# Low halves of the last feed-forward's down weights built by ScalarE and an accumulating GpSimd DMA instead of VectorE

A Trainium2 kernel in raw Bass, reviewed for correctness before it was run.

## The reference

~~~python
import jax, jax.numpy as jnp
from jax import lax
import numpy as np
D_MODEL = 1024
BATCH = 1
SEQ = 512
DEPTH = 1
HEAD_DIM = 64
ROPE_DIM = HEAD_DIM // 4
ROPE_THETA = 500000.0
NORM_EPS = 1e-6
D_FF = 2816
NSA_HEADS = 8
NSA_KV_GROUPS = 2
NSA_HPG = NSA_HEADS // NSA_KV_GROUPS
CMP_BLOCK = 32
CMP_STRIDE = 16
CMP_HIDDEN = 2 * HEAD_DIM
SLC_BLOCK = 64
SLC_TOPN = 16
WIN = 512
Q_BLOCK = 128
FORCE = 1e9
DIL_PAIRS = ((128, 1), (512, 4), (2048, 16))
DIL_GROUPS = len(DIL_PAIRS)
DIL_HEADS = 4
DIL_BLOCK = 128
NSA_Q = NSA_HEADS * HEAD_DIM
NSA_KV = NSA_KV_GROUPS * HEAD_DIM
DIL_W = DIL_HEADS * HEAD_DIM
IN_SIZES = (NSA_Q, 6 * NSA_KV, 3 * NSA_HEADS, 3 * DIL_GROUPS * DIL_W, 2 * D_MODEL)
N_IN = sum(IN_SIZES)
NEG = -1e30
kernel_name = "hybrid_nsa_dilated_macaron_block"
def rmsnorm(x, g):
    x32 = x.astype(jnp.float32)
    y = x32 * lax.rsqrt(jnp.mean(x32 * x32, axis=-1, keepdims=True) + NORM_EPS) * g.astype(jnp.float32)
    return y.astype(x.dtype)
def swiglu(h, w_in, w_out):
    u, v = jnp.split(h @ w_in, 2, axis=-1)
    return (jax.nn.silu(u) * v) @ w_out
def rope_tables(positions):
    inv = jnp.power(ROPE_THETA, -jnp.arange(0, ROPE_DIM, 2, dtype=jnp.float32) / ROPE_DIM)
    ang = positions.astype(jnp.float32)[..., None] * inv
    return jnp.cos(ang), jnp.sin(ang)
def rope_partial(x, cos, sin):
    shp = cos.shape[:2] + (1,) * (x.ndim - 3) + cos.shape[-1:]
    c = cos.reshape(shp).astype(x.dtype)
    s = sin.reshape(shp).astype(x.dtype)
    half = ROPE_DIM // 2
    x1, x2, xp = x[..., :half], x[..., half:ROPE_DIM], x[..., ROPE_DIM:]
    return jnp.concatenate([x1 * c - x2 * s, x2 * c + x1 * s, xp], axis=-1)
def masked_softmax_stats(s, mask):
    s = s.astype(jnp.float32)
    m = jnp.max(jnp.where(mask, s, NEG), axis=-1, keepdims=True)
    e = jnp.exp(jnp.where(mask, s - m, NEG))
    d = jnp.sum(e, axis=-1, keepdims=True)
    return e / jnp.where(d > 0, d, 1.0), m, d
def compress(tok, pos, w1, w2):
    B, T, G, dh = tok.shape
    seg = tok.reshape(B, T // CMP_STRIDE, CMP_STRIDE, G, dh)
    blocks = jnp.concatenate([seg[:, :-1], seg[:, 1:]], axis=2) + pos[None, None, :, None, :]
    n_cmp = blocks.shape[1]
    flat = blocks.transpose(0, 1, 3, 2, 4).reshape(B, n_cmp, G, CMP_BLOCK * dh)
    return jax.nn.silu(flat @ w1) @ w2
def slc_map(n_cmp, n_slc):
    i = np.arange(n_cmp)[:, None]
    j = np.arange(n_slc)[None, :]
    lo = np.maximum(i * CMP_STRIDE, j * SLC_BLOCK)
    hi = np.minimum(i * CMP_STRIDE + CMP_BLOCK, (j + 1) * SLC_BLOCK)
    return (np.maximum(hi - lo, 0) / CMP_BLOCK).astype(np.float32)
def nsa_attention(q, q_rope, kc, vc, ks, vs, kw, vw, gates):
    B, T, G, Hg, dh = q.shape
    n_cmp = kc.shape[1]
    n_slc = T // SLC_BLOCK
    n_sel = min(SLC_TOPN, n_slc)
    scale = HEAD_DIM ** -0.5
    cmap = jnp.asarray(slc_map(n_cmp, n_slc))
    cmp_end = jnp.arange(n_cmp) * CMP_STRIDE + CMP_BLOCK - 1
    blk = jnp.arange(n_slc)
    ks_blk = ks.reshape(B, n_slc, SLC_BLOCK, G, dh).transpose(0, 3, 1, 2, 4)
    vs_blk = vs.reshape(B, n_slc, SLC_BLOCK, G, dh).transpose(0, 3, 1, 2, 4)
    kw_p = jnp.pad(kw, ((0, 0), (WIN, 0), (0, 0), (0, 0)))
    vw_p = jnp.pad(vw, ((0, 0), (WIN, 0), (0, 0), (0, 0)))
    bi = jnp.arange(B)[:, None, None, None]
    gi = jnp.arange(G)[None, :, None, None]
    def block(c):
        t0 = c * Q_BLOCK
        t = t0 + jnp.arange(Q_BLOCK)
        qc = lax.dynamic_slice_in_dim(q, t0, Q_BLOCK, axis=1)
        qr = lax.dynamic_slice_in_dim(q_rope, t0, Q_BLOCK, axis=1)
        gc = lax.dynamic_slice_in_dim(gates, t0, Q_BLOCK, axis=1)
        s = jnp.einsum('bqghd,bngd->bghqn', qc, kc) * scale
        p_c, _, _ = masked_softmax_stats(s, cmp_end[None, :] <= t[:, None])
        o_c = jnp.einsum('bghqn,bngd->bqghd', p_c.astype(vc.dtype), vc)
        imp = jnp.einsum('bghqn,nj->bgqj', p_c, cmap)
        cur = (t // SLC_BLOCK)[:, None]
        valid = blk[None, :] <= cur
        forced = (blk[None, :] == 0) | (blk[None, :] == cur) | (blk[None, :] == cur - 1)
        imp = jnp.where(forced, FORCE, jnp.where(valid, imp, -FORCE))
        top_val, idx = lax.top_k(imp, n_sel)
        sel_ok = top_val > -0.5 * FORCE
        kg = ks_blk[bi, gi, idx]
        vg = vs_blk[bi, gi, idx]
        s = jnp.einsum('bqghd,bgqnkd->bghqnk', qr, kg) * scale
        kpos = idx[..., None] * SLC_BLOCK + jnp.arange(SLC_BLOCK)
        mask_s = sel_ok[..., None] & (kpos <= t[None, None, :, None, None])
        p_s, _, _ = masked_softmax_stats(s.reshape(B, G, Hg, Q_BLOCK, n_sel * SLC_BLOCK),
                                         mask_s.reshape(B, G, 1, Q_BLOCK, n_sel * SLC_BLOCK))
        p_s = p_s.reshape(B, G, Hg, Q_BLOCK, n_sel, SLC_BLOCK)
        o_s = jnp.einsum('bghqnk,bgqnkd->bqghd', p_s.astype(vg.dtype), vg)
        kwc = lax.dynamic_slice_in_dim(kw_p, t0, Q_BLOCK + WIN, axis=1)
        vwc = lax.dynamic_slice_in_dim(vw_p, t0, Q_BLOCK + WIN, axis=1)
        s = jnp.einsum('bqghd,bkgd->bghqk', qr, kwc) * scale
        kp = t0 - WIN + jnp.arange(Q_BLOCK + WIN)
        diff = t[:, None] - kp[None, :]
        p_w, _, _ = masked_softmax_stats(s, (diff >= 0) & (diff < WIN) & (kp[None, :] >= 0))
        o_w = jnp.einsum('bghqk,bkgd->bqghd', p_w.astype(vwc.dtype), vwc)
        return gc[..., 0:1] * o_c + gc[..., 1:2] * o_s + gc[..., 2:3] * o_w
    out = lax.map(block, jnp.arange(T // Q_BLOCK))
    return out.transpose(1, 0, 2, 3, 4, 5).reshape(B, T, G * Hg * dh)
def dilated_group(q, k, v, dilation, span):
    B, T, H, dh = q.shape
    L = T // dilation
    Lp = -(-L // DIL_BLOCK) * DIL_BLOCK
    nb = Lp // DIL_BLOCK
    scale = HEAD_DIM ** -0.5
    def to_sub(a):
        a = a.reshape(B, L, dilation, H, dh).transpose(0, 2, 3, 1, 4)
        return jnp.pad(a, ((0, 0), (0, 0), (0, 0), (0, Lp - L), (0, 0)))
    def with_prev(a):
        a = jnp.pad(a, ((0, 0), (0, 0), (0, 0), (DIL_BLOCK, 0), (0, 0)))
        a = a.reshape(B, dilation, H, nb + 1, DIL_BLOCK, dh)
        return jnp.concatenate([a[:, :, :, :-1], a[:, :, :, 1:]], axis=4)
    qb = to_sub(q).reshape(B, dilation, H, nb, DIL_BLOCK, dh)
    kb = with_prev(to_sub(k))
    vb = with_prev(to_sub(v))
    s = jnp.einsum('brhnqd,brhnkd->brhnqk', qb, kb) * scale
    qi = jnp.arange(nb)[:, None] * DIL_BLOCK + jnp.arange(DIL_BLOCK)[None, :]
    kj = jnp.arange(nb)[:, None] * DIL_BLOCK - DIL_BLOCK + jnp.arange(2 * DIL_BLOCK)[None, :]
    diff = qi[:, :, None] - kj[:, None, :]
    mask = (diff >= 0) & (diff <= span) & (kj[:, None, :] >= 0)
    p, m, d = masked_softmax_stats(s, mask)
    o = jnp.einsum('brhnqk,brhnkd->brhnqd', p.astype(vb.dtype), vb)
    o = o.reshape(B, dilation, H, Lp, dh)[:, :, :, :L].transpose(0, 3, 1, 2, 4).reshape(B, T, H, dh)
    lse = (m + jnp.log(d))[..., 0].reshape(B, dilation, H, Lp)[..., :L]
    lse = lse.transpose(0, 3, 1, 2).reshape(B, T, H)
    return o, lse
def hybrid_mixer(h, cos, sin, w_in, cmp_pos, cmp_w1, cmp_w2, w_branch_nsa, w_branch_dil, w_out):
    B, T, _ = h.shape
    G, Hg, dh = NSA_KV_GROUPS, NSA_HPG, HEAD_DIM
    cuts = np.cumsum(IN_SIZES)[:-1].tolist()
    q_n, kv_n, g_n, qkv_d, g_m = jnp.split(h @ w_in, cuts, axis=-1)
    q_n = q_n.reshape(B, T, NSA_HEADS, dh)
    q_r = rope_partial(q_n, cos, sin).reshape(B, T, G, Hg, dh)
    q_n = q_n.reshape(B, T, G, Hg, dh)
    kv_n = kv_n.reshape(B, T, 6, G, dh)
    kc = compress(kv_n[:, :, 0], cmp_pos[0], cmp_w1[0], cmp_w2[0])
    vc = compress(kv_n[:, :, 1], cmp_pos[1], cmp_w1[1], cmp_w2[1])
    ks = rope_partial(kv_n[:, :, 2], cos, sin)
    kw = rope_partial(kv_n[:, :, 4], cos, sin)
    gates = jax.nn.sigmoid(g_n.astype(jnp.float32)).astype(h.dtype).reshape(B, T, G, Hg, 3)
    y_nsa = nsa_attention(q_n, q_r, kc, vc, ks, kv_n[:, :, 3], kw, kv_n[:, :, 5], gates)
    qkv_d = qkv_d.reshape(B, T, 3, DIL_GROUPS, DIL_HEADS, dh)
    q_d = rope_partial(qkv_d[:, :, 0], cos, sin)
    k_d = rope_partial(qkv_d[:, :, 1], cos, sin)
    outs, lses = [], []
    for gidx, (window, dil) in enumerate(DIL_PAIRS):
        o, lse = dilated_group(q_d[:, :, gidx], k_d[:, :, gidx], qkv_d[:, :, 2, gidx], dil, window // dil)
        outs.append(o)
        lses.append(lse)
    alpha = jax.nn.softmax(jnp.stack(lses, axis=2), axis=2).astype(h.dtype)
    y_dil = jnp.sum(alpha[..., None] * jnp.stack(outs, axis=2), axis=2).reshape(B, T, DIL_W)
    g_m = jax.nn.sigmoid(g_m.astype(jnp.float32)).astype(h.dtype).reshape(B, T, 2, D_MODEL)
    merged = g_m[:, :, 0] * (y_nsa @ w_branch_nsa) + g_m[:, :, 1] * (y_dil @ w_branch_dil)
    return merged @ w_out
def setup_inputs(seed: int = 0) -> dict:
    key = jax.random.key(seed)
    ks = jax.random.split(key, 20)
    f32 = jnp.float32
    def w(k, shape, fan_in):
        return jax.random.normal(k, shape, f32) * fan_in ** -0.5
    def gain(k, shape):
        return 1.0 + 0.02 * jax.random.normal(k, shape, f32)
    x = jax.random.normal(ks[0], (BATCH, SEQ, D_MODEL), f32)
    offset = jax.random.randint(ks[1], (BATCH, 1), 0, 4096, dtype=jnp.int32)
    positions = (offset + jnp.arange(SEQ, dtype=jnp.int32)[None, :]).astype(jnp.int32)
    return {
        "x": x,
        "positions": positions,
        "norm_ffn1": gain(ks[2], (DEPTH, D_MODEL)),
        "ffn1_w_in": w(ks[3], (DEPTH, D_MODEL, 2 * D_FF), D_MODEL),
        "ffn1_w_out": w(ks[4], (DEPTH, D_FF, D_MODEL), D_FF),
        "norm_mix": gain(ks[5], (DEPTH, D_MODEL)),
        "w_in": w(ks[6], (DEPTH, D_MODEL, N_IN), D_MODEL),
        "cmp_pos": 0.02 * jax.random.normal(ks[7], (DEPTH, 2, CMP_BLOCK, HEAD_DIM), f32),
        "cmp_w1": w(ks[8], (DEPTH, 2, CMP_BLOCK * HEAD_DIM, CMP_HIDDEN), CMP_BLOCK * HEAD_DIM),
        "cmp_w2": w(ks[9], (DEPTH, 2, CMP_HIDDEN, HEAD_DIM), CMP_HIDDEN),
        "w_branch_nsa": w(ks[10], (DEPTH, NSA_Q, D_MODEL), NSA_Q),
        "w_branch_dil": w(ks[11], (DEPTH, DIL_W, D_MODEL), DIL_W),
        "w_out": w(ks[12], (DEPTH, D_MODEL, D_MODEL), D_MODEL),
        "norm_ffn2": gain(ks[13], (DEPTH, D_MODEL)),
        "ffn2_w_in": w(ks[14], (DEPTH, D_MODEL, 2 * D_FF), D_MODEL),
        "ffn2_w_out": w(ks[15], (DEPTH, D_FF, D_MODEL), D_FF),
        "norm_final": gain(ks[16], (D_MODEL,)),
    }
def reference(x, positions, norm_ffn1, ffn1_w_in, ffn1_w_out, norm_mix, w_in, cmp_pos, cmp_w1, cmp_w2,
              w_branch_nsa, w_branch_dil, w_out, norm_ffn2, ffn2_w_in, ffn2_w_out, norm_final):
    cos, sin = rope_tables(positions)
    for l in range(DEPTH):
        x = x + 0.5 * swiglu(rmsnorm(x, norm_ffn1[l]), ffn1_w_in[l], ffn1_w_out[l])
        x = x + hybrid_mixer(rmsnorm(x, norm_mix[l]), cos, sin, w_in[l], cmp_pos[l], cmp_w1[l], cmp_w2[l],
                             w_branch_nsa[l], w_branch_dil[l], w_out[l])
        x = x + 0.5 * swiglu(rmsnorm(x, norm_ffn2[l]), ffn2_w_in[l], ffn2_w_out[l])
    return rmsnorm(x, norm_final)
_drawn_inputs = setup_inputs
def setup_inputs(seed=0):
    import zlib
    import numpy as np
    out = dict(_drawn_inputs(seed))
    spreads = {}
    factors = {'norm_ffn1': 6.455,
     'norm_mix': 8.0,
     'cmp_pos': 37.616,
     'norm_ffn2': 18.692,
     'norm_final': 8.163}
    for name, (base, spread) in spreads.items():
        noise = np.random.default_rng([zlib.crc32(name.encode()), seed]).standard_normal(out[name].shape)
        drawn = base * np.exp(spread * noise) if base else spread * noise
        out[name] = __import__('jax').numpy.asarray(drawn.astype(out[name].dtype))
    for name, factor in factors.items():
        out[name] = (out[name] * factor).astype(out[name].dtype)
    return out
~~~

## The kernel before

This version passed the check below.

Parts that the change does not touch are left out, as marked.

~~~python
from contextlib import ExitStack
import numpy as np
import concourse.bass as bass
from concourse import mybir
ALU = mybir.AluOpType
ACT = mybir.ActivationFunctionType
AX = mybir.AxisListType
F32 = mybir.dt.float32
F32R = mybir.dt.float32r
BF16 = mybir.dt.bfloat16
I32 = mybir.dt.int32
P = 128
T = 512
D = 1024
FF = 2816
TT = T // P
KD = D // P
FT = FF // P
HALF = FT // 2
DH = 64
HPG = 4
NCMP = 31
NC = 32
KCOL = 512
GCOL = KCOL + 6 * P
DCOL = GCOL + 24
DW = 3 * 256
MCOL = DCOL + 3 * DW
SCALE = DH ** -0.5
EPS = 1e-6
BIG = 2.0 ** 100
FAR = 3.0e38
THETA = 500000.0
TWO_PI = (6.28125, 0.0019350051879882812, 3.0199159819e-07)
MAGIC = 12582912.0
CLS = 4
NEAR = 2 * P
BAND = NEAR + CLS - 1
CAUSAL = 4 * P
CMPCOL = CAUSAL + P
BANDCOL = CMPCOL + P + NEAR
FARCOL = BANDCOL + BAND
MASKS = FARCOL + BAND
SLOT = 16 * P
NG = 24
VCOL = 2 * P + NG
# ... lines 47 to 71 left out
def build(nc, x, positions, norm_ffn1, ffn1_w_in, ffn1_w_out, norm_mix, w_in, cmp_pos, cmp_w1, cmp_w2,
# ... lines 73 to 75 left out
    with outer:
        def sem(name):
            return outer.enter_context(nc.semaphore(name))
        def sb(name, shape, dt=F32, scope=outer):
            return scope.enter_context(nc.sbuf_tensor(name, shape, dt))
# ... lines 81 to 142 left out
        ps = outer.enter_context(nc.psum_tensor("ps", [P, 8, T], F32))
# ... lines 144 to 146 left out
        MU = []
# ... lines 148 to 151 left out
        U_CTOK = columns([KCOL, KCOL + P], P)
        U_K = columns([KCOL + 2 * P, KCOL + 4 * P], P)
        MU.append((KD * VCOL, [((0, KD, VCOL), win[:, :, at:at + c], 0, to)
                               for at, c, to in ((KCOL + 3 * P, P, 0), (KCOL + 5 * P, P, P), (GCOL, NG, 2 * P))], True))
        U_V = len(MU) - 1
        U_Q = []
# ... lines 158 to 162 left out
        U_VD = [columns([DCOL + 2 * DW + g * 256, DCOL + 2 * DW + g * 256 + P], P) for g in range(3)]
# ... lines 164 to 167 left out
        U_QK = [[(heads_swapped if g else lambda cols: columns(cols, P))(
# ... lines 169 to 171 left out
        U_GM, U_BR = {}, {}
# ... lines 173 to 181 left out
                                 ((1024, 2, 256), dil_w[:, :, cs])], True))
            U_BR[mm] = len(MU) - 1
            gate_unit(2 * mm + 3)
        wo = ktiles(w_out[0])
        U_WO = []
        for mm in range(KD // 2):
            cs = slice(mm * 256, mm * 256 + 256)
            MU.append((SLOT, [((h * 1024, 4, 256), wo[:, 4 * h:4 * h + 4, cs]) for h in range(2)], True))
            U_WO.append(len(MU) - 1)
        FU, FU2 = FT + 2 * KD, FT + FT // 2
        MIX0 = FU
        FFN2 = MIX0 + len(MU)
        N_UNITS = FFN2 + FU2
        landed_at = []
        total = [0, 0]
        for j in range(N_UNITS):
            n = len(MU[j - MIX0][1]) if MIX0 <= j < FFN2 else 2
            total[j % 2] += 16 * n
            landed_at.append(total[j % 2])
        landed = [sem("weights_landed_0"), sem("weights_landed_1")]
        hi_ready = sem("weight_hi_ready")
        lo_ready = sem("weight_lo_ready")
        part_landed = [sem(f"first_unit_part_landed_{h}") for h in range(3)]
        part_hi = sem("first_unit_part_hi_ready")
        part_lo = sem("first_unit_part_lo_ready")
        gate_hi = sem("second_unit_gate_hi_ready")
        gate_lo = sem("second_unit_gate_lo_ready")
        gain_landed = sem("first_gain_landed")
        more_gains = sem("other_gains_in_psum")
        cleared = sem("warm_up_operands_cleared")
        w1_landed = sem("cmp_w1_landed")
        hidden_psum = sem("cmp_hidden_in_psum")
        const_landed = sem("const_landed")
        vec_landed = sem("gains_and_cmp_pos_landed")
        x_landed = [sem(f"x_features_landed_{h}") for h in range(3)]
        gains_psum = sem("gains_in_psum")
        gains_ready = sem("gains_ready")
        pos_landed = sem("positions_landed")
        small_landed = sem("mixer_constants_landed")
        tokens_landed = sem("shifted_tokens_landed")
        out_landed = sem("out_landed")
        xt_psum = sem("x_transposed_in_psum")
        x_new = sem("residual_ready")
# ... lines 225 to 285 left out
        ITEMS = []
# ... lines 287 to 289 left out
        N_NSA = len(ITEMS)
        LAST_OF = [ITEMS.index(("nsa", hh, 1, (TT - 1,))) for hh in range(HPG)]
# ... lines 292 to 300 left out
        def ends_pair(n):
            if n < N_NSA:
                return LAST_OF.index(n) if n in LAST_OF else None
            return HPG + (n - N_NSA) // CLS if (n - N_NSA) % CLS == CLS - 1 else None
        Q_ROPE, Q_RAW, KS, KW = 0, 4, 8, 9
        QD = [10, 0]
        KDS = [13, 4]
        CH = [("t", U_CTOK, 0, "tok0"), ("t", U_CTOK, 1, "tok1"), ("t", U_K, 0, "ks"), ("t", U_K, 1, "kw")]
# ... lines 309 to 313 left out
        N_CH2 = len(CH)
        CH += [("t", U_QK[1][g], i, f"{'qk'[i]}d1{g}") for g in range(3) for i in range(2)]
        N_CH3 = len(CH)
        CH += [("t", U_GM[m], i, f"gm{2 * m + i}") for m in range(2) for i in range(2)]
        slot_of = {"tok0": 10, "tok1": 11, "ks": KS, "kw": KW}
        slot_of |= {f"q{i}": Q_RAW + i for i in range(4)}
        slot_of |= {f"{'qk'[i]}d{hp}{g}": (QD, KDS)[i][hp] + g for i in range(2) for hp in range(2) for g in range(3)}
        roped_slot = {n: (Q_ROPE + int(n[1]) if n[0] == "q" and len(n) == 2 else s)
                      for n, s in slot_of.items() if not n.startswith("tok")}
        ROPED = [c for c, ch in enumerate(CH) if ch[3] in roped_slot]
        last_chunk = {}
        for c, ch in enumerate(CH):
            last_chunk[ch[1]] = c
        def final_view(tt):
            return w_raw[:, tt // 2, (tt % 2) * D:(tt % 2) * D + D]
        def final_bank(tt):
            return (4, 6, 0, 2)[tt]
        def tile_of(t, m):
            return t[:, bass.ds(m, 1), :].rearrange("p a t -> p (a t)")
        def before_in_slot(j):
            return j - 2
        def release(j):
            if j < MIX0:
                return ffn_sems[0]["unit_done"], j + 1
            if j >= FFN2:
                return ffn_sems[1]["unit_done"], j - FFN2 + 1
            u = j - MIX0
            if u in last_chunk:
                return proj_psum, last_chunk[u] + 1
            for m, unit in U_GM.items():
                if u == unit:
                    return gm_psum, m - 1
            for m2, unit in U_BR.items():
                if u == unit:
                    return br_psum, 2 * m2 + 2
            return wo_psum, 2 * U_WO.index(u) + 2
        def width_of(j):
            if MIX0 <= j < FFN2:
                return MU[j - MIX0][0]
            return SLOT if j < FT or j >= FFN2 else HALF * P
        def ends_unit(c):
            return last_chunk[CH[c][1]] == c
        def chunks(a, b):
            return [("chunk", c) for c in range(a, b)]
        N_PRE = N_CH1 + 1
        C_V, C_Q = 4, 8
        STEPS = [("first_chunks",), ("chunk", 2, (0, KD // 2)), ("rstd",), ("chunk", 2, (KD // 2, KD)),
# ... lines 361 to 367 left out
        PIECES = [piece for c in range(N_PRE, len(CH)) for piece in pieces_of(c)]
        N_QKV = sum(c < N_CH3 for c, _, _ in PIECES)
        WHOLE = (10, 12, 16, 20, 22)
# ... lines 371 to 384 left out
        SPLITS = {0: CH[C_Q + 3][1] + 2}
# ... lines 386 to 389 left out
        LATE = 2
# ... lines 391 to 405 left out
        def probs_t_of(n):
            return probs_t[:, n % 2, :]
        def wait_probs_t_free(eng, n):
            if n >= 2:
                eng.wait_ge(pv_psum, n - 1)
        def splits_y(n):
            return n - N_NSA - 2 if 0 <= n - N_NSA - 2 < 5 else None
# ... lines 413 to 416 left out
        block = outer.enter_context(nc.Block())
        def load(sp, j, s, pieces):
            for piece in pieces:
                (at, k, c), src = piece[0], piece[1]
                p0 = piece[2] if len(piece) > 2 else 0
                rows = src.shape[0]
                dst = w_raw[p0:p0 + rows, s, at:at + k * c].rearrange("p (k c) -> p k c", k=k)
                if len(piece) > 3:
                    dst = dst[:, :, piece[3]:piece[3] + src.shape[2]]
                sp.dma_start(dst, src).then_inc(landed[s], 16)
        def sync_ffn(sp, base, wi, wd, before=None):
            wi, wd = ktiles(wi[0]), ktiles(wd[0])
            k0 = base
            def up(i, s, wait):
                f = 2 * i + s
                if wait:
                    sp.wait_ge(lo_ready, k0 + f - 1)
                load(sp, None, (base + s) % 2,
                     [((0, KD, P), wi[:, :, bass.ds(f * P, P)]), ((KD * P, KD, P), wi[:, :, bass.ds(f * P + FF, P)])])
            if before:
                before()
            for s in range(1 if before else 0, 2):
                up(0, s, base > 0)
            with sp.Fori(1, FT // 2) as i:
                for s in range(2):
                    up(i, s, True)
            if base:
                for d in range(FT // 2):
                    sp.wait_ge(lo_ready, k0 + FT + d - 1)
                    load(sp, None, (base + FT + d) % 2,
                         [((i * D, 1, D), wd[:, 2 * d + i:2 * d + i + 1, :]) for i in range(2)])
                return
            with sp.Fori(0, KD) as m:
                for s in range(2):
                    sp.wait_ge(lo_ready, k0 + FT + 2 * m + s - 1)
                    load(sp, None, (base + s) % 2,
                         [((0, 6, P), wd[:, s * HALF:s * HALF + 6, bass.ds(m * P, P)]),
                          ((6 * P, 5, P), wd[:, s * HALF + 6:(s + 1) * HALF, bass.ds(m * P, P)])])
        def first_part(t, h):
            return t[:, 0, 0:SLOT].rearrange("p (i k c) -> p i k c", i=2, k=KD)[:, :, 2 * h:2 * h + 2, :]
        def load_first(eng, h):
            wi = ktiles(ffn1_w_in[0])
            for i in range(2):
                eng.dma_start(first_part(w_raw, h)[:, i],
                              wi[:, 2 * h:2 * h + 2, i * FF:i * FF + P]).then_inc(part_landed[h] if h < 3 else landed[0], 16)
        def second_gate(t):
            return t[:, 1, 0:KD * P]
        def x_bank(m):
            return ps[:, 2 + m if m < 6 else m - 4, :]
        @block.sync
        def _(sp):
            xv = x[0].rearrange("(t p) d -> p t d", p=P)
            def load_x(part, m0, m1, n):
                for tt in range(0, TT, n):
                    sp.dma_start(x_nat[:, tt:tt + n, m0 * P:m1 * P], xv[:, tt:tt + n, m0 * P:m1 * P]).then_inc(
                        x_landed[part], 16)
            def first_loads():
                load_first(sp, 0)
                load_x(0, 0, 2, 2)
                load_first(sp, 1)
                load_x(1, 2, 4, 2)
                load_first(sp, 2)
# ... lines 479 to 481 left out
            for u, (_, pieces, _) in enumerate(MU):
                j = MIX0 + u
                sp.wait_ge(lo_ready, j - 1)
                load(sp, j, j % 2, pieces)
                if u == U_Q[0]:
                    sp.wait_ge(proj_read, 2)
                    for kv in range(2):
                        for par in range(2):
# ... lines 490 to 494 left out
            for tt in range(TT - 1):
                sp.wait_ge(fin_dve, 2 * tt + 2)
                sp.dma_start(ov[:, tt, :], final_view(tt)).then_inc(out_landed, 16)
            sp.wait_ge(fin_act, 1)
            sp.dma_start(ov[:, TT - 1, 0:T], final_view(TT - 1)[:, 0:T]).then_inc(out_landed, 16)
            sp.wait_ge(fin_dve, 2 * TT - 1)
            sp.dma_start(ov[:, TT - 1, T:D], final_view(TT - 1)[:, T:D]).then_inc(out_landed, 16)
            sp.wait_ge(out_landed, 16 * (TT + 1))
        def pool_squares(pe, n):
            for m in range(KD):
# ... lines 505 to 510 left out
                else:
                    pe.wait_ge(acc_done, v)
                    nc.gpsimd.tensor_tensor(sumsq[:, :], sumsq[:, :], square[:, m % 2, :], ALU.add).then_inc(acc_done, 1)
        def pool_rope(pl, c):
            r = ROPED.index(c)
            x = pool[:, slot_of[CH[c][3]], :]
            pl.wait_ge(proj_read, c + 1)
            if r:
                pl.wait_ge(rope_done, r)
            for at in (0, DH):
                for i, j in ((0, 8), (8, 0)):
                    pl.dma_start(tmp_a[at + i:at + i + 8, :], x[at + j:at + j + 8, :]).then_inc(swap_landed, 16)
            if c == C_Q + 3:
                pl.wait_ge(scaled_ready, 2)
            nc.gpsimd.tensor_tensor(tmp_b[:, :], x, cos_t[:, :], ALU.mult).then_inc(cos_ready, 1)
            pl.wait_ge(swap_landed, 64 * (r + 1))
            nc.gpsimd.tensor_tensor(tmp_a[:, :], tmp_a[:, :], sin_t[:, :], ALU.mult).then_inc(sin_ready, 1)
            pl.wait_ge(cos_ready, r + 1)
            pl.wait_ge(sin_ready, r + 1)
            out_, a, b = pool[:, roped_slot[CH[c][3]], :], tmp_a[:, :], tmp_b[:, :]
            if roped_by_class(CH[c][3]):
                out_ = out_.rearrange("p (r i) -> p i r", r=CLS)
                a, b = (t.rearrange("p (i r) -> p i r", r=CLS) for t in (a, b))
            nc.gpsimd.tensor_tensor(out_, a, b, ALU.add).then_inc(rope_done, 1)
        def pool_values_by_class(pl, c):
            _, _, tt, name = CH[c]
            pl.wait_ge(proj_read, c + 1)
            n = P // CLS
            for r in range(CLS):
                pl.dma_start(v_dil[tt * n:tt * n + n, r, int(name[2]), :],
                             v_stage[r:P:CLS, tt, :]).then_inc(class_landed[tt], 16)
        @block.gpsimd
        def _(pl):
            for i, g in ((1, norm_mix[0]), (2, norm_ffn2[0]), (3, norm_final)):
                pl.dma_start(vec_rows[i * KD:i * KD + KD, :], g.rearrange("(m p) -> m p", p=P)).then_inc(vec_landed, 16)
            pl.dma_start(vec_rows[32:64, :], cmp_pos[0].rearrange("v (j r) d -> (v j) (r d)", r=2)).then_inc(vec_landed, 16)
            pl.wait_ge(x_landed[2], 16 * TT)
            pl.dma_start(cos_t[:, :].bitcast(I32), positions.broadcast_to([P, T])).then_inc(pos_landed, 16)
            pool_squares(pl, 1)
            pl.wait_ge(ffn_sems[0]["unit_done"], FU)
            pl.dma_start(mask[:, :], masks).then_inc(small_landed, 16)
            for kv, dst in enumerate(cmp_w1_tiles):
                pl.dma_start(dst, cmp_w1[0, kv].rearrange("(j q) h -> q j h", q=P)).then_inc(w1_landed, 16)
            pl.dma_start(w2[:, :, :], cmp_w2[0].rearrange("v h d -> h v d")).then_inc(small_landed, 16)
            nc.gpsimd.memset(k_cmp[:, :], 0.0)
            nc.gpsimd.memset(probs_t[:, :, :], 0.0).then_inc(padded, 1)
            for c in range(len(CH)):
                if c in ROPED:
                    pool_rope(pl, c)
                elif by_class(CH[c][3]):
                    pool_values_by_class(pl, c)
            pool_squares(pl, 2)
            pl.wait_ge(acc_done, KD * 3)
            pl.dma_start(gain_row[:, :, :].rearrange("p a c -> p (a c)"),
                         norm_final.rearrange("(a d) -> a d", a=1).broadcast_to([P, D])).then_inc(gain_row_landed, 16)
        def act_split(act, j, it=0):
            s, k = j % 2, j
            if j >= N_UNITS:
                return
            act.wait_ge(landed[s], landed_at[j] + 32 * it)
            if k >= 2:
                done, value = release(before_in_slot(j))
                act.wait_ge(done, value + 2 * it)
            w = width_of(j)
            nc.scalar.activation(w_hi[:, s, 0:w], w_raw[:, s, 0:w], ACT.Copy).then_inc(hi_ready, 1)
        def act_split_first(act, h):
            act.wait_ge(part_landed[h] if h < 3 else landed[0], 32)
            nc.scalar.activation(first_part(w_hi, h), first_part(w_raw, h),
                                 ACT.Copy).then_inc(part_hi if h < 3 else hi_ready, 1)
        def act_split_second(act):
            act.wait_ge(landed[1], 32)
            nc.scalar.activation(second_gate(w_hi), second_gate(w_raw), ACT.Copy).then_inc(gate_hi, 1)
            nc.scalar.activation(w_hi[:, 1, KD * P:SLOT], w_raw[:, 1, KD * P:SLOT], ACT.Copy).then_inc(hi_ready, 1)
        def act_first_hi(act, m):
            act.wait_ge(xt_psum, m + 1)
            nc.scalar.activation(xg_hi[:, m, :], x_bank(m), ACT.Copy, scale=gains[:, 0, m:m + 1]).then_inc(g_hi, 1)
        def act_token_squares(act, tt):
            if tt:
                act.wait_ge(acc_done, 2 * tt)
            nc.scalar.activation(square[:, :, :].rearrange("p a c -> p (a c)"), x_nat[:, tt, :], ACT.Square,
                                 accum_out=x_sums[:, tt:tt + 1]).then_inc(acc_done, 2)
        def act_gain(act, n, m0, it=0):
            m, v = m0 + it, KD * n + m0 + it
            act.wait_ge(x_new, v + 1)
            if KD * n + m0 >= 2:
                act.wait_ge(acc_done, v - 1)
            nc.scalar.activation(tile_of(xg_hi, m), tile_of(xT, m), ACT.Copy,
                                 scale=gains[:, n, bass.ds(m, 1)]).then_inc(g_hi, 1)
            nc.scalar.activation(square[:, m0 % 2, :], tile_of(xT, m), ACT.Square).then_inc(sq_ready, 1)
        def act_std(act, n):
            act.wait_ge(var_ready, n + 1)
            nc.scalar.activation(norm_s[:, 1, :], norm_s[:, 0, :], ACT.Sqrt).then_inc(std_ready, 1)
        def act_ffn(act, i, base, norm):
            S = ffn_sems[i]
            def evac(f):
                act.wait_ge(S["gate_scaled"], f + 1)
                nc.scalar.activation(tmp_a[:, :], tmp_a[:, :], ACT.Silu).then_inc(S["silu_ready"], 1)
                act.wait_ge(S["prod_ready"], f + 1)
                nc.scalar.activation(tile_of(p_hi, f), tmp_b[:, :], ACT.Copy).then_inc(S["prod_hi"], 1)
            act_std(act, norm)
            act_split(act, base + 2)
# ... lines 612 to 623 left out
            for s in range(2):
                act_split(act, base + FT + s)
                evac(FT - 2 + s)
                if i == 0 and s:
                    act.wait_ge(rope_args, 1)
                    nc.scalar.activation(sin_t[:, :], sin_t[:, :], ACT.Sin, scale=0.5).then_inc(rope_sines, 1)
                    nc.scalar.activation(cos_t[:, :], cos_t[:, :], ACT.Sin).then_inc(rope_sines, 1)
            if i:
# ... lines 632 to 646 left out
        def act_exp(act, n):
# ... lines 648 to 651 left out
            if it[0] == "cmp":
                nc.scalar.activation(probs[:, e, :], probs[:, e, :], ACT.Exp, scale=SCALE).then_inc(exp_ready, 1)
                return
            if it[0] == "nsa":
# ... lines 656 to 669 left out
        def act_copy_probs(act, n):
# ... lines 671 to 674 left out
            if it[0] == "cmp":
                nc.scalar.activation(cmp_probs_t[:, :].rearrange("p (g k) -> p g k", g=2), ps[:, item_banks(n), :],
                                     ACT.Copy).then_inc(pt_act, 1)
            else:
                nk = width_of_item(it) if it[0] == "nsa" else T
                nc.scalar.activation(both[:, :, 0:nk], ps[:, item_banks(n), 0:nk], ACT.Copy).then_inc(pt_act, 1)
        def act_y(act, n):
            act.wait_ge(pv_psum, n + 1)
            src, dst = ps[:, y_bank(ends_pair(n)), :], y[:, ends_pair(n), :]
            if n >= N_NSA:
                src, dst = src.rearrange("p (r i) -> p r i", r=CLS), dst.rearrange("p (i r) -> p r i", r=CLS)
            nc.scalar.activation(dst, src, ACT.Copy).then_inc(y_read, 1)
        def act_sigmoid(act, m):
            if m >= 2:
# ... lines 689 to 692 left out
        def act_split_y(act, c):
            act.wait_ge(y_read, c + 1)
            act.wait_ge(scores_psum, N_NSA + CLS)
            nc.scalar.activation(y_parts[c][0][:, :], y[:, c, :], ACT.Copy).then_inc(y_hi_ready, 1)
        def act_attend(act, a, b):
            def split_after(n):
# ... lines 699 to 718 left out
        def act_final(act):
# ... lines 720 to 732 left out
            nc.scalar.activation(final_view(TT - 1)[:, 0:T], tmp_a[:, :], ACT.Copy,
                                 scale=rstd_col[:, TT - 1:TT]).then_inc(fin_act, 1)
        @block.scalar
        def _(act):
# ... lines 737 to 774 left out
            for m in range(KD):
                if m % 2 == 0 and m + 2 < KD:
                    act_split(act, MIX0 + U_GM[m + 2] + 2)
                act.wait_ge(merged_ready, m + 1)
                nc.scalar.activation(merged[m][0][:, :], gate_args(m)[0], ACT.Copy).then_inc(m_hi, 1)
                if m % 2:
                    act_split(act, MIX0 + U_BR[m // 2] + 2)
# ... lines 782 to 796 left out
        V = nc.vector
        def dve_split(dve, j, it=0, half=None):
            s, k = j % 2, j
            if j >= N_UNITS:
                return
            w = width_of(j)
            c = slice(0, w) if half is None else slice(half * w // 2, (half + 1) * w // 2)
            dve.wait_ge(hi_ready, k + 1 + 2 * it)
            lo = V.tensor_tensor(w_lo[:, s, c], w_raw[:, s, c], w_hi[:, s, c].bitcast(F32), ALU.subtract)
            if half != 0:
                lo.then_inc(lo_ready, 1)
        def dve_split_first(dve, h):
            if h < 3:
                dve.wait_ge(part_hi, h + 1)
            else:
                dve.wait_ge(hi_ready, 1)
            V.tensor_tensor(first_part(w_lo, h), first_part(w_raw, h), first_part(w_hi, h).bitcast(F32),
                            ALU.subtract).then_inc(part_lo if h < 3 else lo_ready, 1)
        def dve_split_second(dve):
            dve.wait_ge(gate_hi, 1)
            V.tensor_tensor(second_gate(w_lo), second_gate(w_raw), second_gate(w_hi).bitcast(F32),
                            ALU.subtract).then_inc(gate_lo, 1)
            dve.wait_ge(hi_ready, 2)
            V.tensor_tensor(w_lo[:, 1, KD * P:SLOT], w_raw[:, 1, KD * P:SLOT], w_hi[:, 1, KD * P:SLOT].bitcast(F32),
                            ALU.subtract).then_inc(lo_ready, 1)
        def dve_first_copy(dve, m):
            V.tensor_copy(xT[:, m, :], x_bank(m)).then_inc(x_new, 1)
# ... lines 824 to 829 left out
        def dve_rstd(dve, n):
# ... lines 831 to 835 left out
            V.tensor_scalar(var, ps[:, 7, 0:2 * TT].rearrange("p (t two) -> p t two", two=2)[:, :, 0] if n else x_sums[:, :],
                            1.0 / D, EPS, ALU.mult, ALU.add).then_inc(var_ready, 1)
            dve.wait_ge(std_ready, n + 1)
            link(dve, V.reciprocal(inv, std))
# ... lines 840 to 853 left out
        def dve_ffn(dve, i, base, norm):
            S = ffn_sems[i]
# ... lines 856 to 867 left out
            def residual(m0, it=0):
                v = KD * (norm + 1) + m0 + it
                dve.wait_ge(S["unit_done"], FT + 2 * (m0 + it + 1))
                V.scalar_tensor_tensor(out=tile_of(xT, m0 + it), in0=ps[:, 4 + m0 % 2, :], scalar=0.5,
                                       in1=tile_of(xT, m0 + it), op0=ALU.mult, op1=ALU.add).then_inc(x_new, 1)
                dve_gain(dve, norm + 1, m0, it)
            dve_rstd(dve, norm)
            dve_split(dve, base + 2)
            dve_row(dve, norm)
            evac(0, 0)
            dve_split(dve, base + 3)
            evac(1, 1)
            if i == 0:
                dve_rope_tables(dve, 0)
            with dve.Fori(1, FT // 2 - 1) as it:
                for s in range(2):
                    dve_split(dve, base + s + 2, it)
                    evac(2 * it + s, s)
            for s in range(2):
                dve_split(dve, base + FT + s)
                evac(FT - 2 + s, s)
                if i == 0:
                    dve_rope_tables(dve, 1 + s)
            if i:
                for d in range(2, FT // 2):
                    dve_split(dve, base + FT + d)
                return
            with dve.Fori(0, KD // 2 - 1) as it:
                for ml in range(2):
                    dve_split(dve, base + FT + 2 * ml + 2, 2 * it)
                    dve_split(dve, base + FT + 2 * ml + 3, 2 * it)
                    residual(ml, 2 * it)
            for ml in range(2):
                for h in range(2):
                    dve_split(dve, base + FU - 2 + 2 * ml + h)
                residual(KD - 2 + ml)
        def dve_rope_tables(dve, part):
            angle = sin_t[:, :]
            if part == 0:
                dve.wait_ge(pos_landed, 16)
                link(dve, V.tensor_copy(angle, cos_t[:, :].bitcast(I32)))
                link(dve, V.tensor_scalar(angle, angle, freq, None, ALU.mult))
            elif part == 1:
                turns = tmp_a[:, :]
                link(dve, V.tensor_scalar(turns, angle, float(1 / (2 * np.pi)), MAGIC, ALU.mult, ALU.add))
                link(dve, V.tensor_scalar(turns, turns, MAGIC, None, ALU.subtract))
                for piece in TWO_PI:
                    link(dve, V.scalar_tensor_tensor(out=angle, in0=turns, scalar=-piece, in1=angle,
                                                     op0=ALU.mult, op1=ALU.add))
                link(dve, V.scalar_tensor_tensor(out=turns, in0=angle, scalar=-1.0, in1=angle,
                                                 op0=ALU.mult, op1=ALU.max))
                V.tensor_scalar(cos_t[:, :], turns, -0.5, float(np.pi / 2), ALU.mult, ALU.add).then_inc(rope_args, 1)
                dve.wait_ge(rope_args, 1)
            else:
# ... lines 922 to 1058 left out
        def dve_final(dve):
            sums, var, std, inv, t = (last_stats[:, at:at + n] for at, n in ((0, 8), (8, 4), (12, 4), (16, 4), (20, 4)))
            dve.wait_ge(gain_row_landed, 16)
            for tt in range(TT):
# ... lines 1063 to 1068 left out
                dve.wait_ge(fin_squares, tt + 1)
                V.tensor_scalar(var[:, c], sums[:, c], 1.0 / D, 4 * EPS, ALU.mult, ALU.add).then_inc(fin_var, 1)
                dve.wait_ge(fin_std, tt + 1)
                link(dve, V.reciprocal(inv[:, c], std[:, c]))
# ... lines 1073 to 1082 left out
        def _(dve):
# ... lines 1084 to 1134 left out
            for m in range(KD):
# ... lines 1136 to 1143 left out
                dve.wait_ge(merge_read, m + 1)
                V.tensor_tensor(ga, ga, gb, ALU.add).then_inc(merged_ready, 1)
                dve.wait_ge(m_hi, m + 1)
                V.tensor_tensor(merged[m][1][:, :], ga, merged[m][0][:, :].bitcast(F32),
# ... lines 1148 to 1158 left out
            for m in range(KD):
                dve.wait_ge(wo_psum, m + 1)
                V.tensor_tensor(xT[:, m, :], ps[:, wo_bank(m), :], xT[:, m, :], ALU.add).then_inc(x_new, 1)
                dve_gain(dve, 2, m)
                if m % 2:
# ... lines 1164 to 1204 left out
                        yield last
        def pe_first_transposes(pe, m0, m1):
            part = min(m0 // 2, 2)
            pe.wait_ge(x_landed[part], 16 * (2, 2, TT)[part])
            for m in range(m0, m1):
                if m == 5:
                    pe.wait_ge(gains_ready, 1)
                if m > 5:
                    pe.wait_ge(x_new, m - 5)
                for tt in range(TT):
                    last = nc.tensor.transpose(x_bank(m)[:, tt * P:tt * P + P], x_nat[:, tt, m * P:m * P + P], ident)
                last.then_inc(xt_psum, 1)
        def pe_other_gains(pe):
            pe.wait_ge(x_new, KD)
            pe.wait_ge(vec_landed, 16 * 4)
            nc.tensor.transpose(ps[:, 7, 0:64], vec_rows[:, :], ident[0:64, 0:64]).then_inc(more_gains, 1)
        def pe_natural_down(pe, base):
            S = ffn_sems[1]
            for d in range(FT // 2):
                j, ends = base + FT + d, d == FT // 2 - 1
                sl = j % 2
                pe.wait_ge(lo_ready, j + 1)
                pe.wait_ge(S["prod_lo"], 2 * d + 2)
                if d == 0:
                    pe.wait_ge(x_doubled, 1)
                for tt in range(TT):
                    tokens = slice(tt * P, tt * P + P)
                    if d == 0 and tt == 2:
                        pe.wait_ge(S["gate_scaled"], FT)
                        pe.wait_ge(S["value_scaled"], FT)
                    for h in range(2):
                        bank = ps[:, final_bank(tt) + h, :]
                        if d == 0:
                            for m in range(4):
                                mm(bank[:, m * P:m * P + P], xT[:, 4 * h + m, tokens], ident, start=(m == 0), stop=False,
                                   is_transpose=True)
                        for i in range(2):
                            ph, pl = p_hi[:, 2 * d + i, tokens], p_lo[:, 2 * d + i, tokens]
                            wh, wl = (w[:, sl, i * D + h * T:i * D + h * T + T] for w in (w_hi, w_lo))
                            mm(bank, ph, wh, start=False, stop=False)
                            mm(bank, ph, wl, start=False, stop=False)
                            last = mm(bank, pl, wh, start=False, stop=(ends and i == 1))
                        if ends:
                            last.then_inc(fin_psum, 1)
                if not ends:
                    last.then_inc(S["unit_done"], 1)
        def pe_ffn(pe, i, base, norm):
            S = ffn_sems[i]
            k0 = base
            def up(f, s, steps=()):
                sl = (base + s) % 2
                first = norm == 0 and isinstance(f, int) and f < 2
                if not first:
                    pe.wait_ge(lo_ready, k0 + f + 1)
                elif f == 1:
                    pe.wait_ge(x_new, 4)
                    pe.wait_ge(gate_hi, 1)
                if isinstance(f, int) and f == 0:
                    def operands(k):
                        if norm == 0 and k in (1, 3, 4):
                            pe_first_transposes(pe, *{1: (2, 4), 3: (4, 6), 4: (6, 8)}[k])
                        if norm == 0 and k % 2 == 0:
                            if k < KD - 2:
                                pe.wait_ge(part_lo, k // 2 + 1)
                            else:
                                pe.wait_ge(lo_ready, 1)
                        pe.wait_ge(g_hi, KD * norm + k + 1)
                    def low_part(k):
# ... lines 1273 to 1288 left out
                if steps:
                    steps[0]()
                    if norm == 0:
                        pe.wait_ge(lo_ready, 2)
                    three_pass(ps[:, 2 * s + 1, :], v[:KD // 2], final=False)
                    steps[1]()
# ... lines 1295 to 1299 left out
            def down(m0, it=0, first=False):
# ... lines 1301 to 1304 left out
                for h in range(2):
                    sl = (base + h) % 2
                    pe.wait_ge(lo_ready, k0 + FT + 2 * (m0 + it) + h + 1)
                    if first:
                        pe.wait_ge(S["prod_lo"], (h + 1) * HALF)
# ... lines 1310 to 1355 left out
        def pe_scores(pe, n):
# ... lines 1357 to 1390 left out
            if n == N_NSA:
                pe.wait_ge(rope_done, ROPED.index(N_CH2))
            if n == N_NSA + CLS:
                pe.wait_ge(rope_done, len(ROPED))
# ... lines 1395 to 1473 left out
        def pe_fill(pe, n):
            c, part = FILL[n]
            pe.wait_ge(lo_ready, MIX0 + CH[c][1] + 1)
            pe_chunk(pe, c, part)
        def pe_attend(pe, a, b):
            pe_fill(pe, -1)
            for n in range(a, b, 2):
# ... lines 1481 to 1491 left out
                if n + 1 in FILL:
                    pe_fill(pe, n + 1)
            pe.wait_ge(lo_ready, MIX0 + U_GM[2] + 1)
            pe.wait_ge(proj_read, len(CH))
            pe_merge_gate(pe, 2, 0)
# ... lines 1497 to 1504 left out
        def _(pe):
# ... lines 1506 to 1513 left out
            for step in STEPS:
                if step[0] == "first_chunks":
                    pe.wait_ge(lo_ready, MIX0 + 1)
                    for last in two_products((ps[:, 0, :], ps[:, 1, :]), MIX0 % 2,
                                             lambda k: pe.wait_ge(g_lo, KD + k + 1)):
                        last.then_inc(proj_psum, 1)
                elif step[0] == "chunk":
                    c = step[1]
                    pe.wait_ge(lo_ready, MIX0 + CH[c][1] + 1)
                    pe_chunk(pe, c, *step[2:])
                elif step[0] == "rstd":
# ... lines 1525 to 1561 left out
            for p in range(KD // 2):
                for m in (2 * p + 2, None, 2 * p + 3):
                    if m is None:
                        j = MIX0 + U_BR[p]
                        pe.wait_ge(lo_ready, j + 1)
                        for ml in range(2):
                            b0 = merge_banks(ml)[1]
# ... lines 1569 to 1576 left out
                    elif 2 < m < KD:
                        pe.wait_ge(lo_ready, MIX0 + U_GM[m] + 1)
                        if m >= 4:
                            pe.wait_ge(gm_scaled, m - 3)
                        pe_merge_gate(pe, m, 0)
                        pe_merge_gate(pe, m, 1)
            pe.wait_ge(lo_ready, MIX0 + U_WO[0] + 1)
            pe.wait_ge(merge_read, KD - 1)
            sl = (MIX0 + U_WO[0]) % 2
# ... lines 1586 to 1592 left out
            for m in range(2, KD):
                sl = (MIX0 + U_WO[m // 2]) % 2
                pe.wait_ge(lo_ready, MIX0 + U_WO[m // 2] + 1)
                if m not in (4, 5):
                    pe.wait_ge(x_new, 2 * KD + m - 1)
# ... lines 1598 to 1600 left out
_INS = ["x", "positions", "norm_ffn1", "ffn1_w_in", "ffn1_w_out", "norm_mix", "w_in", "cmp_pos", "cmp_w1",
        "cmp_w2", "w_branch_nsa", "w_branch_dil", "w_out", "norm_ffn2", "ffn2_w_in", "ffn2_w_out", "norm_final"]
def kernel(**inputs):
# ... lines 1604 to 1607 left out
    def give(name, a):
        arrays[name] = a
        args.append(nc.dram_tensor(name, a.shape, mybir.dt.from_np(a.dtype), kind="ExternalInput").ap())
# ... lines 1611 to 1615 left out
    args.append(nc.dram_tensor("out_0", (1, T, D), F32, kind="ExternalOutput").ap())
# ... lines 1617 to 1620 left out
~~~

## The change

The change takes the low-part split of the last nine down-projection weight units of the second feed-forward off VectorE. ScalarE writes the rounded high part, then its negation into `w_lo`, and a GpSimd-issued DMA with `accum_op=ALU.add` adds the raw weights, leaving raw minus high. The new semaphores `minus_hi` and `lo_summed` carry the hand-off. `wait_low` selects the right semaphore for the weight loader and TensorE, so VectorE is free in the tail of the kernel.

~~~diff
--- before.py
+++ after.py
@@ -199,8 +199,10 @@
             total[j % 2] += 16 * n
             landed_at.append(total[j % 2])
         landed = [sem("weights_landed_0"), sem("weights_landed_1")]
         hi_ready = sem("weight_hi_ready")
+        minus_hi = sem("last_weights_minus_hi_ready")
+        lo_summed = sem("last_weights_lo_summed")
         lo_ready = sem("weight_lo_ready")
         part_landed = [sem(f"first_unit_part_landed_{h}") for h in range(3)]
         part_hi = sem("first_unit_part_hi_ready")
         part_lo = sem("first_unit_part_lo_ready")
@@ -331,8 +333,14 @@
         def tile_of(t, m):
             return t[:, bass.ds(m, 1), :].rearrange("p a t -> p (a t)")
         def before_in_slot(j):
             return j - 2
+        SUMMED = [FFN2 + FT + d for d in range(2, FT // 2)]
+        def wait_low(eng, j):
+            if j in SUMMED:
+                eng.wait_ge(lo_summed, 16 * (SUMMED.index(j) + 1))
+            else:
+                eng.wait_ge(lo_ready, j + 1)
         def release(j):
             if j < MIX0:
                 return ffn_sems[0]["unit_done"], j + 1
             if j >= FFN2:
@@ -441,9 +449,9 @@
                 for s in range(2):
                     up(i, s, True)
             if base:
                 for d in range(FT // 2):
-                    sp.wait_ge(lo_ready, k0 + FT + d - 1)
+                    wait_low(sp, k0 + FT + d - 2)
                     load(sp, None, (base + FT + d) % 2,
                          [((i * D, 1, D), wd[:, 2 * d + i:2 * d + i + 1, :]) for i in range(2)])
                 return
             with sp.Fori(0, KD) as m:
@@ -562,8 +570,11 @@
             pool_squares(pl, 2)
             pl.wait_ge(acc_done, KD * 3)
             pl.dma_start(gain_row[:, :, :].rearrange("p a c -> p (a c)"),
                          norm_final.rearrange("(a d) -> a d", a=1).broadcast_to([P, D])).then_inc(gain_row_landed, 16)
+            for n, j in enumerate(SUMMED):
+                pl.wait_ge(minus_hi, n + 1)
+                pl.dma_start(w_lo[:, j % 2, 0:SLOT], w_raw[:, j % 2, 0:SLOT], accum_op=ALU.add).then_inc(lo_summed, 16)
         def act_split(act, j, it=0):
             s, k = j % 2, j
             if j >= N_UNITS:
                 return
@@ -572,8 +583,12 @@
                 done, value = release(before_in_slot(j))
                 act.wait_ge(done, value + 2 * it)
             w = width_of(j)
             nc.scalar.activation(w_hi[:, s, 0:w], w_raw[:, s, 0:w], ACT.Copy).then_inc(hi_ready, 1)
+            if j in SUMMED:
+                act.wait_ge(hi_ready, j + 1)
+                nc.scalar.activation(w_lo[:, s, 0:w], w_hi[:, s, 0:w].bitcast(F32), ACT.Copy,
+                                     scale=-1.0).then_inc(minus_hi, 1)
         def act_split_first(act, h):
             act.wait_ge(part_landed[h] if h < 3 else landed[0], 32)
             nc.scalar.activation(first_part(w_hi, h), first_part(w_raw, h),
                                  ACT.Copy).then_inc(part_hi if h < 3 else hi_ready, 1)
@@ -888,10 +903,8 @@
                 evac(FT - 2 + s, s)
                 if i == 0:
                     dve_rope_tables(dve, 1 + s)
             if i:
-                for d in range(2, FT // 2):
-                    dve_split(dve, base + FT + d)
                 return
             with dve.Fori(0, KD // 2 - 1) as it:
                 for ml in range(2):
                     dve_split(dve, base + FT + 2 * ml + 2, 2 * it)
@@ -1222,9 +1235,9 @@
             S = ffn_sems[1]
             for d in range(FT // 2):
                 j, ends = base + FT + d, d == FT // 2 - 1
                 sl = j % 2
-                pe.wait_ge(lo_ready, j + 1)
+                wait_low(pe, j)
                 pe.wait_ge(S["prod_lo"], 2 * d + 2)
                 if d == 0:
                     pe.wait_ge(x_doubled, 1)
                 for tt in range(TT):
~~~

## The check

The check is the build for the chip, then a run in the instruction-level simulator with its race detector on. The run must end, and the outputs must be finite and agree with the reference within bounds. The ways it can end:

A. it passes
B. a data race: two accesses to the same memory (SBUF, PSUM or DRAM) that nothing orders, a PSUM bank conflict among them
C. a semaphore race: a wait that different increments can meet, or an increment or clear that is not ordered with a wait and can change what the wait sees
D. deadlock or hang: instructions wait on each other for ever, whether the build finds the cycle, the simulator stops, or the run times out
E. NaN or inf turns up in an output or on the way
F. wrong values: finite, but they differ from the reference by more than the check allows
G. a read of memory that was never written or still holds another tile's data, or an access out of bounds
H. the build refuses the kernel: no space, an operand or instruction that the hardware rules do not allow, or a check of the builder such as low-precision accumulation
I. the chip stops the program with an error

## The review, before the run

**Units and counts.** `FT` is 22, so `SUMMED` holds d = 2..10, which is nine units. VectorE still splits d = 0 and 1, so `lo_ready` ends at FFN2+24. TensorE uses `wait_low(pe, j)`: d = 0 and 1 wait on `lo_ready`, and d = 2..10 wait on `lo_summed` at 16 to 144. The loader uses `wait_low(sp, k0 + FT + d - 2)`: d = 0..3 stay on `lo_ready` with the old value, and d = 4..10 wait for 16 to 112. Nine DMAs of 16 give 144, so every threshold is reachable.

**High part, then its negation.** `act.wait_ge(hi_ready, j + 1)` orders the same-engine read of `w_hi`. `hi_ready` rises once per unit, so j + 1 is right. The ScalarE calls for these units are left out of the listing. They are taken to be a Python loop like those of VectorE, TensorE and SP. The visible looped calls use j values outside `SUMMED`.

**`w_lo` reuse.** ScalarE overwrites slot j % 2 only after `release(before_in_slot(j))`, meaning TensorE has finished unit j-2. TensorE had itself waited for that unit's low part. This is safe if that wait proves that unit's own DMA complete.

**`w_raw` into the DMA.** Pool waits `minus_hi`, ScalarE waited `landed[s]` before that, so the load is ordered before the DMA read.

**`w_raw` as output staging.** `final_view` is written after `fin_psum`. TensorE raises that only after waiting for `lo_summed` at 128 and 144, so removing VectorE's own waits loses nothing there.

**Deadlock.** Pool reaches the new loop after `pool_squares(pl, 2)` and the gain row, both settled before these units. The chain is load, ScalarE, Pool DMA, then TensorE and the load two units on. No cycle appears.

**`lo_summed` with two DMAs in flight.** This deserves the least trust. One semaphore serves both slots, and Pool does not wait for DMA n before issuing DMA n+1. It waits only for `minus_hi` at n+2.

For unit j+1, ScalarE needs `landed` for j+1 and `unit_done` of j-1. The load of j+1 needs only `wait_low` of j-1. Neither path contains a wait for DMA n, which belongs to unit j.

Take n = 0, unit d = 2. Once TensorE finishes d = 1 it sits at `lo_summed >= 16`. ScalarE may at the same time split d = 3 and Pool may issue DMA 1. Nothing in the synchronization orders DMA 1's increments after that wait. The 16 can then be made of parts of both DMAs, or of DMA 1 alone. SP's wait before reloading slot 0 for d = 4 has the same exposure.

The Trainium skill's page "DMA: Bandwidth & Descriptors" describes this case and asks for one semaphore per in-flight slot, because completion is not FIFO. The kernel's loads of `w_raw` and x follow that: `landed` is a pair by slot, and `x_landed` and `part_landed` are lists by part. In likely timing a 1 MiB DMA finishes during TensorE's 48 matmuls of the preceding unit. That is luck of duration, and a detector working on ordering does not accept it.

**DMA legality.** Accumulate must be issued from GpSimd, and it is. `w_lo` appears to be float32r while `w_raw` is float32, so the transfer both casts and accumulates. The same page allows each on SWDGE but does not show the pair together, so a refusal is possible. Rows are 2048 elements, in bounds, and no destination element is named twice.

**Numerics.** -w_hi is exact, and w_raw - w_hi is the same residual as before. Values would differ only if the DMA rounded the source before adding, which would zero the low part.

**Uninitialised reads.** `w_lo` is fully written by ScalarE over `0:w`, with w = SLOT, before the accumulate reads it.

Chances: A 0.19, B 0.05, C 0.56, D 0.02, E 0.01, F 0.05, G 0.01, H 0.10, I 0.01.

Forecast: C

## The result

The version failed with a semaphore race.

~~~text
SemaphoreRace: Pool (I-666) increments semaphore 104:last_weights_lo_summed from 16 to 32 and is not ordered after SP (I-312)'s wait for it >= 16, which can be met by Pool (I-664) (incremented it to 16) and also by this update: on hardware the wait may pass after either.
~~~

## The repair

A later version passed the same check. Against the failing version:

~~~diff
--- before.py
+++ after.py
@@ -195,19 +195,19 @@
         landed_at = []
         total = [0, 0]
         for j in range(N_UNITS):
             n = len(MU[j - MIX0][1]) if MIX0 <= j < FFN2 else 2
             total[j % 2] += 16 * n
             landed_at.append(total[j % 2])
         landed = [sem("weights_landed_0"), sem("weights_landed_1")]
         hi_ready = sem("weight_hi_ready")
         minus_hi = sem("last_weights_minus_hi_ready")
-        lo_summed = sem("last_weights_lo_summed")
+        lo_summed = [sem(f"last_weights_lo_summed_{s}") for s in range(2)]
         lo_ready = sem("weight_lo_ready")
         part_landed = [sem(f"first_unit_part_landed_{h}") for h in range(3)]
         part_hi = sem("first_unit_part_hi_ready")
         part_lo = sem("first_unit_part_lo_ready")
         gate_hi = sem("second_unit_gate_hi_ready")
         gate_lo = sem("second_unit_gate_lo_ready")
         gain_landed = sem("first_gain_landed")
         more_gains = sem("other_gains_in_psum")
         cleared = sem("warm_up_operands_cleared")
@@ -331,19 +331,19 @@
         def final_bank(tt):
             return (4, 6, 0, 2)[tt]
         def tile_of(t, m):
             return t[:, bass.ds(m, 1), :].rearrange("p a t -> p (a t)")
         def before_in_slot(j):
             return j - 2
         SUMMED = [FFN2 + FT + d for d in range(2, FT // 2)]
         def wait_low(eng, j):
             if j in SUMMED:
-                eng.wait_ge(lo_summed, 16 * (SUMMED.index(j) + 1))
+                eng.wait_ge(lo_summed[j % 2], 16 * (SUMMED.index(j) // 2 + 1))
             else:
                 eng.wait_ge(lo_ready, j + 1)
         def release(j):
             if j < MIX0:
                 return ffn_sems[0]["unit_done"], j + 1
             if j >= FFN2:
                 return ffn_sems[1]["unit_done"], j - FFN2 + 1
             u = j - MIX0
             if u in last_chunk:
@@ -567,19 +567,19 @@
                     pool_rope(pl, c)
                 elif by_class(CH[c][3]):
                     pool_values_by_class(pl, c)
             pool_squares(pl, 2)
             pl.wait_ge(acc_done, KD * 3)
             pl.dma_start(gain_row[:, :, :].rearrange("p a c -> p (a c)"),
                          norm_final.rearrange("(a d) -> a d", a=1).broadcast_to([P, D])).then_inc(gain_row_landed, 16)
             for n, j in enumerate(SUMMED):
                 pl.wait_ge(minus_hi, n + 1)
-                pl.dma_start(w_lo[:, j % 2, 0:SLOT], w_raw[:, j % 2, 0:SLOT], accum_op=ALU.add).then_inc(lo_summed, 16)
+                pl.dma_start(w_lo[:, j % 2, 0:SLOT], w_raw[:, j % 2, 0:SLOT], accum_op=ALU.add).then_inc(lo_summed[j % 2], 16)
         def act_split(act, j, it=0):
             s, k = j % 2, j
             if j >= N_UNITS:
                 return
             act.wait_ge(landed[s], landed_at[j] + 32 * it)
             if k >= 2:
                 done, value = release(before_in_slot(j))
                 act.wait_ge(done, value + 2 * it)
             w = width_of(j)
~~~

## Why

**The fault.** One semaphore counts two DMAs that can be in flight together. Pool raises it for every unit of `SUMMED`, in both weight slots:

`pl.dma_start(w_lo[:, j % 2, 0:SLOT], w_raw[:, j % 2, 0:SLOT], accum_op=ALU.add).then_inc(lo_summed, 16)`

The only wait in that Pool loop is `pl.wait_ge(minus_hi, n + 1)`. The readers wait through `eng.wait_ge(lo_summed, 16 * (SUMMED.index(j) + 1))`, which takes a total as proof that one particular DMA has ended.

**The message, counted out.** `SUMMED` starts at d = 2, so index 0 is d = 2 and its threshold is 16. SP calls `wait_low(sp, k0 + FT + d - 2)`. For d = 2 and 3 that falls on `lo_ready`. For d = 4 it falls on unit d = 2, so this is SP's only wait for 16. Only the Pool loop raises `lo_summed`. The update to 16 is therefore DMA n = 0 (d = 2), and the update from 16 to 32 is DMA n = 1 (d = 3).

DMA n = 1 needs `minus_hi >= 2`. ScalarE gives that after splitting d = 3, which needs, beyond ScalarE's own earlier work, two things:
- the load of d = 3 has landed; SP issues that load before the wait in question, and the last wait in front of the load is for d = 1;
- `unit_done` for d = 1, from `release(before_in_slot(j))`.

Neither depends on DMA n = 0 having ended or on SP having passed its wait. DMA n = 1's increments can therefore arrive while SP still waits for 16, and they can meet that wait. That is the tool's "which can be met by Pool (I-664) (incremented it to 16) and also by this update".

**The repair.** It has three edits, and all three belong to the cure:
- `lo_summed = [sem(f"last_weights_lo_summed_{s}") for s in range(2)]` makes one semaphore per slot.
- `.then_inc(lo_summed[j % 2], 16)` raises the semaphore of the DMA's own slot.
- `eng.wait_ge(lo_summed[j % 2], 16 * (SUMMED.index(j) // 2 + 1))` counts within the slot. Indices 0, 2, 4, 6, 8 need 16 to 80, and indices 1, 3, 5, 7 need 16 to 64. With the old formula the thresholds would run to 144, which neither semaphore reaches (not run).

This is a cure and does not merely silence the check, because the next increment of the same semaphore now lies behind both waits. The next DMA in a slot is for unit j + 2. Its ScalarE split needs the load of j + 2, which SP issues after its own wait for j. The split also needs `unit_done` of j, which TensorE raises after its wait for j. The last unit in each slot has no successor. No added wait between the two slots' DMAs was needed, so they may still overlap.

**Not settled.** The message names SP's wait only. By the same reasoning TensorE's wait for d = 2 is exposed too, and so are the later thresholds of both engines, except TensorE's last, 144, which needs all nine DMAs; no tool line shows it. The lines that call `act_split` for these units are left out, so their order rests on the visible function body. The later version passed with the same accumulating DMA, so that instruction and its numerics were not at fault.

## On a chip

Yes, it could do harm: the Trainium skill's page "DMA: Bandwidth & Descriptors" says that two DMAs in flight on one semaphore can satisfy a wait before the earlier one has landed, with stale data seen on trn2 in one test program. By the code, SP could then reload `w_raw` while the first accumulate still reads it, and TensorE could use a `w_lo` that still holds part of minus the high half. Whether this kernel's timing would ever bring that about is not run.

## The review in hindsight

The review was right in letter and in cause. The deciding step was asking what holds back the next DMA, after the totals had been found reachable: "Neither path contains a wait for DMA n, which belongs to unit j." It had just listed the prerequisites of DMA n + 1 one by one and found the completion of DMA n missing from all of them.

It led with TensorE's wait and named SP's reload for d = 4 second; the tool reported SP's. It calls that reload "slot 0", a parity the visible lines do not establish, and nothing depends on it.

The 0.10 given to a refusal of the accumulating DMA was a fair doubt on what was shown. The run reached the semaphore check, and the repaired version kept that DMA and passed.

## What to carry to other kernels

When work moves from a compute engine to DMAs, check the completion semaphore again: a running total that served the engine's in-order results does not identify one DMA among several in flight. For each wait, ask what must happen before the next increment of the same semaphore, and whether that wait is among it. Where buffers alternate, use one semaphore per slot, count the thresholds within the slot, and check that the slot's next DMA lies behind every wait for the one before it. Reachable totals and the absence of a deadlock say nothing about this fault.
